# A change to a kernel

A Trainium2 kernel in Tile for eight cores. Each change is traced through the code before it is run; then its result is given, and at the end why.

## The inputs

From the reference program:

~~~python
D_MODEL = 1024
BATCH = 1
SEQ = 1024
DEPTH = 1
N_MIXERS = 2
EXPAND = 2
D_INNER = EXPAND * D_MODEL
SSD_HEAD_DIM = 64
SSD_HEADS = D_INNER // SSD_HEAD_DIM
SSD_GROUPS = 8
SSD_STATE = 128
SSD_CONV = 5
SSD_CHUNK = 128
CONV_DIM = D_INNER + 2 * SSD_GROUPS * SSD_STATE
SSD_IN = D_INNER + CONV_DIM + 2 * SSD_HEADS
POOL_WINDOWS = (2, 4, 8, 16)
POOL_GROUPS = len(POOL_WINDOWS)
POOL_GROUP_DIM = D_INNER // POOL_GROUPS
POOL_IN = 2 * D_INNER
EPS = 1e-6
DT_MIN = 1e-3
DT_MAX = 1e-1
kernel_name = "bidir_ssd_pool_hybrid"
_drawn_inputs = setup_float32
def setup_float32(seed: int = 0) -> dict:
    key = jax.random.key(0)
    ks = jax.random.split(key, 20)
    n_ssd = len(range(0, DEPTH, N_MIXERS))
    n_pool = DEPTH - n_ssd
    f32 = jnp.float32
    x = jax.random.normal(ks[0], (BATCH, SEQ, D_MODEL), f32)
    norm_w = 1.0 + 0.02 * jax.random.normal(ks[1], (DEPTH, D_MODEL), f32)
    ssd_w_in = jax.random.normal(ks[2], (n_ssd, D_MODEL, SSD_IN), f32) * D_MODEL ** -0.5
    ssd_conv_w = jax.random.normal(ks[3], (n_ssd, SSD_CONV, CONV_DIM), f32) * SSD_CONV ** -0.5
    ssd_conv_b = 0.02 * jax.random.normal(ks[4], (n_ssd, CONV_DIM), f32)
    dt0 = jnp.exp(jax.random.uniform(ks[5], (n_ssd, 2, SSD_HEADS), f32,
                                     math.log(DT_MIN), math.log(DT_MAX)))
    ssd_dt_bias = dt0 + jnp.log(-jnp.expm1(-dt0))
    ssd_a_log = jnp.log(jax.random.uniform(ks[6], (n_ssd, 2, SSD_HEADS), f32, 1.0, 16.0))
    ssd_d = 1.0 + 0.1 * jax.random.normal(ks[7], (n_ssd, SSD_HEADS), f32)
    ssd_norm_w = 1.0 + 0.02 * jax.random.normal(ks[8], (n_ssd, D_INNER), f32)
    ssd_w_out = jax.random.normal(ks[9], (n_ssd, D_INNER, D_MODEL), f32) * D_INNER ** -0.5
    pool_w_in = jax.random.normal(ks[10], (n_pool, D_MODEL, POOL_IN), f32) * D_MODEL ** -0.5
    pool_mix_w = jax.random.normal(ks[11], (n_pool, POOL_GROUPS, POOL_GROUP_DIM, POOL_GROUP_DIM),
                                   f32) * POOL_GROUP_DIM ** -0.5
    pool_scale = 1.0 + 0.1 * jax.random.normal(ks[12], (n_pool, D_INNER), f32)
    pool_w_out = jax.random.normal(ks[13], (n_pool, D_INNER, D_MODEL), f32) * D_INNER ** -0.5
    final_norm_w = 1.0 + 0.02 * jax.random.normal(ks[14], (D_MODEL,), f32)
    return {"x": x, "norm_w": norm_w,
            "ssd_w_in": ssd_w_in, "ssd_conv_w": ssd_conv_w, "ssd_conv_b": ssd_conv_b,
            "ssd_dt_bias": ssd_dt_bias, "ssd_a_log": ssd_a_log, "ssd_d": ssd_d,
            "ssd_norm_w": ssd_norm_w, "ssd_w_out": ssd_w_out,
            "pool_w_in": pool_w_in, "pool_mix_w": pool_mix_w, "pool_scale": pool_scale,
            "pool_w_out": pool_w_out, "final_norm_w": final_norm_w}
def setup_float32(seed=0):
    import zlib
    import numpy as np
    out = dict(_drawn_inputs(seed))
    spreads = {}
    factors = {}
    for name, (base, spread) in spreads.items():
        noise = np.random.default_rng([zlib.crc32(name.encode()), seed]).standard_normal(out[name].shape)
        drawn = base * np.exp(spread * noise) if base else spread * noise
        out[name] = __import__('jax').numpy.asarray(drawn.astype(out[name].dtype))
    for name, factor in factors.items():
        out[name] = (out[name] * factor).astype(out[name].dtype)
    return out
def setup_inputs():
    return {k: jnp.asarray(v).astype(jnp.bfloat16) for k, v in setup_float32(0).items()}
~~~

## The kernel

This version passes the check below.

~~~python
from concourse import mybir
import concourse.bass as bass
from concourse.kernels.custom_comms.operand import get_peer_info
from concourse.libnrt import PhysicalAddress, logical_to_physical_core_id
ALL = ("core_a", "core_b", "hbm")
BF = mybir.dt.bfloat16
F32 = mybir.dt.float32
AF = mybir.ActivationFunctionType
OP = mybir.AluOpType
EPS = 1e-6
GROUPS = [list(range(8))]
def input_shard_spec():
    return {
        "ssd_w_out": (None, ALL, None),
        "ssd_norm_w": (None, ALL),
        "final_norm_w": (ALL,),
        "ssd_d": (None, ALL),
        "ssd_dt_bias": (None, None, ALL),
        "ssd_a_log": (None, None, ALL),
    }
def core_at(arm, rank):
    logical = arm.logical - arm.logical % 8 + rank
    return PhysicalAddress.from_phys(logical_to_physical_core_id(logical, arm.node_id_4), node_id=arm.node_id_4)
class Banks:
    def __init__(self, pool, banks):
        self.pool, self.banks, self.n = pool, banks, 0
    def tile(self, shape, dtype, name):
        b = self.banks[self.n % len(self.banks)]
        self.n += 1
        return self.pool.tile(shape, dtype, name=name, tag=f"bank{b}")
def kernel(tc, ins, outs):
    nc = tc.nc
    V, G, S, T, SP = nc.vector, nc.gpsimd, nc.scalar, nc.tensor, nc.sync
    x, win, wout = ins["x"], ins["ssd_w_in"], ins["ssd_w_out"]
    convw, convb = ins["ssd_conv_w"], ins["ssd_conv_b"]
    out = outs[0]
    LNEXP = "natural_log_exp_and_others"
    order = [3, 4, 2, 5, 1, 6, 0, 7]
    forder = [0, 7, 1, 6, 2, 5, 3, 4]
    ck = lambda c: slice(128 * c, 128 * c + 128)
    with (
        tc.sbuf_pool(name="const", bufs=1) as cp,
        tc.sbuf_pool(name="big", bufs=1) as bp,
        tc.sbuf_pool(name="work", bufs=3) as wp,
        tc.sbuf_pool(name="row", bufs=2) as qp,
        tc.psum_pool(name="ps", bufs=1) as ps_pool,
        tc.manual_schedule(),
    ):
        pA, pC = Banks(ps_pool, range(5)), Banks(ps_pool, range(5, 8))
        pO, pY, pP = Banks(ps_pool, [0]), Banks(ps_pool, [1, 2]), Banks(ps_pool, [3, 4])
        ident = cp.tile([128, 128], BF, name="ident")
        masks = cp.tile([128, 2, 128], BF, name="masks")
        smask = cp.tile([128, 2, 128], BF, name="smask")
        ones = cp.tile([128, 128], BF, name="ones")
        epst = cp.tile([128, 1], F32, name="epst")
        nrm = cp.tile([8, 128], BF, name="nrm")
        snrm = cp.tile([2, 128], BF, name="snrm")
        prm = cp.tile([6, 4, 128], BF, name="prm")
        dtb = cp.tile([128, 8], BF, name="dtb")
        alog = cp.tile([128, 8], BF, name="alog")
        drow = cp.tile([128, 4], BF, name="drow")
        xT = bp.tile([128, 8, 1024], BF, name="xT", tag="xT")
        xTn = bp.tile([128, 8, 1024], BF, name="xTn", tag="xTn")
        Wbc = bp.tile([128, 8, 2, 128], BF, name="Wbc", tag="Wbc")
        Wx = bp.tile([128, 8, 256], BF, name="Wx", tag="Wx")
        Wz = bp.tile([128, 8, 256], BF, name="Wz", tag="Wz")
        Wdt64 = bp.tile([128, 8, 2, 32], BF, name="Wdt64")
        Wdt = bp.tile([128, 8, 2, 4], BF, name="Wdt")
        xres = bp.tile([128, 8, 128], BF, name="xres")
        wo = bp.tile([128, 2, 1024], BF, name="wo")
        fnw = bp.tile([128, 128], BF, name="fnw")
        def xload(eng, k):
            eng.dma_start(out=xT[:, k, :], in_=x[0, :, ck(k)], transpose=True)
        V.memset(ones[:], 1.0)
        V.memset(epst[:], EPS)
        mhalf = cp.tile([128, 1], F32, name="mhalf")
        V.memset(mhalf[:], -0.5)
        def tri(dst, op, pat, mult):
            G.affine_select(out=dst, in_=ones[:], pattern=[[pat, 128]], compare_op=op, fill=0.0,
                            base=0, channel_multiplier=mult)
        wv_ = win[0].rearrange("(k p) c -> p k c", p=128)
        wbc_ = win[0, :, 4096:6144].rearrange("(k p) (b c) -> p k b c", p=128, b=2)
        S.preload_act_table_set(LNEXP)
        for k in range(8):
            xload(SP, k)
        G.dma_start(out=nrm[0:8, :], in_=ins["norm_w"][0].rearrange("(k p) -> k p", p=128))
        pid_g = G.partition_id()
        tri(ident[:], OP.is_equal, -1, 1)
        for k in range(0, 8, 2):
            G.dma_start(out=Wx[:, k:k + 2], in_=wv_[:, k:k + 2, bass.ds(pid_g * 256 + 2048, 256)])
        G.dma_start(out=Wdt64[:], in_=wv_[:, :, 6144:6208].rearrange("p k (d j) -> p k d j", d=2))
        G.dma_start(out=prm[0:5, 0:2, :], in_=convw[0, :, 2048:4096].rearrange("k (b c) -> k b c", b=2)[:, :, bass.ds(pid_g * 128, 128)])
        G.dma_start(out=prm[0:5, 2:4, :], in_=convw[0, :, bass.ds(pid_g * 256, 256)].rearrange("k (t p) -> k t p", p=128))
        G.dma_start(out=prm[5:6, 0:2, :], in_=convb[:, 2048:4096].rearrange("k (b c) -> k b c", b=2)[:, :, bass.ds(pid_g * 128, 128)])
        G.dma_start(out=prm[5:6, 2:4, :], in_=convb[:, bass.ds(pid_g * 256, 256)].rearrange("k (t p) -> k t p", p=128))
        for q, (o, pt, mu) in enumerate(((OP.is_ge, 1, -1), (OP.is_ge, -1, 1))):
            tri(masks[:, q, :], o, pt, mu)
        for q, (o, pt, mu) in enumerate(((OP.is_gt, -1, 1), (OP.is_gt, 1, -1))):
            tri(smask[:, q, :], o, pt, mu)
        pid_s = SP.partition_id()
        SP.dma_start(out=dtb[:], in_=ins["ssd_dt_bias"][0].flatten().unsqueeze(0).to_broadcast([128, 8]))
        SP.dma_start(out=alog[:], in_=ins["ssd_a_log"][0].flatten().unsqueeze(0).to_broadcast([128, 8]))
        SP.dma_start(out=drow[:], in_=ins["ssd_d"][:].to_broadcast([128, 4]))
        SP.dma_start(out=snrm[:], in_=ins["ssd_norm_w"][0].rearrange("(k p) -> k p", p=128))
        SP.dma_start(out=fnw[:], in_=ins["final_norm_w"][:].unsqueeze(0).to_broadcast([128, 128]))
        SP.dma_start(out=wo[:], in_=wout[0].rearrange("(k p) e -> p k e", p=128))
        SP.dma_start(out=xres[:], in_=x[0, :, bass.ds(pid_s * 128, 128)].rearrange("(c p) e -> p c e", p=128))
        pre = [bp.tile([128, 1028], BF, name=f"pre{t}") for t in range(4)]
        for t in range(4):
            G.memset(pre[t][:, 0:2], 0.0)
            G.memset(pre[t][:, 1026:1028], 0.0)
        warm = pC.tile([128, 128], F32, name="warm")
        for _ in range(34):
            T.matmul(warm[:], ones[:], ones[:], start=True, stop=True)
        nps = pC.tile([128, 8], BF, name="nps")
        T.transpose(nps[:], nrm[:], ident[0:8, 0:8])
        ncol = cp.tile([128, 8], F32, name="ncol")
        V.tensor_copy(ncol[:], nps[:])
        G.tensor_copy(Wdt[:], Wdt64[:, :, :, bass.ds(pid_g * 4, 4)])
        for j in range(2):
            G.dma_start(out=Wbc[:, :, j], in_=wbc_[:, :, j, bass.ds(pid_g * 128, 128)])
        hall = bp.tile([128, 8, 8, 130], BF, name="hall")
        G.dma_start(out=Wz[:], in_=wv_[:, :, bass.ds(pid_g * 256, 256)])
        G.memset(hall[:].bitcast(F32), 0.0)
        accX = {i: pA.tile([128, 512], F32, name=f"accX{i}") for i in (2, 3, 0, 1)}
        dtps = pC.tile([128, 8, 8], F32, name="dtps")
        ssp = pC.tile([128, 8], F32, name="ssp")
        pcol = cp.tile([128, 4, 6], F32, name="pcol")
        pcolb = cp.tile([128, 4, 6], BF, name="pcolb")
        dgw = bp.tile([128, 4, 5, 128], BF, name="dgw", tag="dgw")
        aneg = cp.tile([128, 8], F32, name="aneg")
        sqs = {}
        def dtmm(k):
            for c in range(8):
                T.matmul(dtps[:, c, :], xTn[:, k, ck(c)], Wdt[:, k].rearrange("p a b -> p (a b)"),
                         start=(k == 0 and c == 0), stop=(k == 7), skip_group_check=True)
        def ssmm(k):
            for c in range(8):
                T.matmul(ssp[:, c:c + 1], sqs[k][:, ck(c)], ones[:, 0:1],
                         start=(k == 0 and c == 0), stop=(k == 6), skip_group_check=True)
        for k in range(8):
            sqs[k] = qp.tile([128, 1024], BF, name="sq", tag="sq", bufs=6)
            S.activation(sqs[k][:], xT[:, k, :], AF.Square)
            V.tensor_scalar(xTn[:, k, :], xT[:, k, :], ncol[:, k:k + 1], None, OP.mult)
            if k % 2 == 0 and k >= 2:
                V.tensor_tensor(sqs[k - 2][:], sqs[k - 2][:], sqs[k - 1][:], OP.add)
            for t in range(2):
                for h in range(2):
                    T.matmul(accX[2 * t + h][:], Wx[:, k, 128 * t:128 * t + 128], xTn[:, k, 512 * h:512 * h + 512],
                             start=(k == 0), stop=(k == 7))
            if k % 2 and k >= 3:
                ssmm(k - 3)
        V.tensor_tensor(sqs[6][:], sqs[6][:], sqs[7][:], OP.add)
        for k in range(3):
            dtmm(k)
        ssmm(6)
        for k in range(3, 8):
            dtmm(k)
        rl = cp.tile([128, 8], F32, name="rl")
        rlb = cp.tile([128, 8], BF, name="rlb")
        S.activation(aneg[:], alog[:], AF.Exp)
        V.tensor_scalar(aneg[:], aneg[:], -1.0, None, OP.mult)
        S.activation(rl[:], ssp[:], AF.Ln, scale=1.0 / 1024, bias=epst[:])
        S.activation(rl[:], rl[:], AF.Exp, scale=-0.5)
        V.tensor_copy(rlb[:], rl[:])
        def evac_pre(t, h, ps):
            V.tensor_tensor(pre[t][:, 2 + 512 * h:2 + 512 * h + 512], ps[:], rbc[:, 512 * h:512 * h + 512], OP.mult)
        def bcproj(t, h):
            a = pA.tile([128, 512], F32, name="accbc")
            for k in range(8):
                T.matmul(a[:], Wbc[:, k, t, :], xTn[:, k, 512 * h:512 * h + 512],
                         start=(k == 0), stop=(k == 7))
            return a
        v = cp.tile([128, 8, 8], F32, name="v")
        av = cp.tile([128, 8, 8], F32, name="av")
        dt = cp.tile([128, 8, 8], F32, name="dt")
        dA = cp.tile([128, 8, 8], F32, name="dA")
        ahi = cp.tile([128, 8, 8], BF, name="ahi")
        alo = cp.tile([128, 8, 8], BF, name="alo")
        V.tensor_tensor(v[:], dtps[:], rl[:].unsqueeze(2).to_broadcast([128, 8, 8]), OP.mult)
        V.tensor_tensor(v[:], v[:], dtb[:].unsqueeze(1).to_broadcast([128, 8, 8]), OP.add)
        V.scalar_tensor_tensor(av[:], v[:], -1.0, v[:], OP.mult, OP.max)
        rbc = bp.tile([128, 1024], F32, name="rbc")
        for h in range(2):
            rps = pC.tile([128, 4, 128], F32, name="rps")
            for j in range(4):
                T.matmul(rps[:, j, :], rlb[:, 4 * h + j:4 * h + j + 1].to_broadcast([128, 128]), ident[:], start=True, stop=True)
            (S.copy if h == 0 else V.tensor_copy)(rbc[:, 512 * h:512 * h + 512], rps[:].rearrange("p a b -> p (a b)"))
        pps = pC.tile([128, 4, 6], BF, name="pps")
        for t in range(4):
            T.transpose(pps[:, t, :], prm[:, t, :], ident[0:6, 0:6])
        V.tensor_copy(pcol[:], pps[:])
        V.tensor_copy(pcolb[:], pps[:])
        S.activation(av[:], av[:], AF.Exp, scale=-1.0)
        S.activation(av[:], av[:], AF.Ln, bias=1.0)
        V.scalar_tensor_tensor(dt[:], v[:], 0.0, av[:], OP.max, OP.add)
        V.tensor_tensor(dA[:], dt[:], aneg[:].unsqueeze(1).to_broadcast([128, 8, 8]), OP.mult)
        V.tensor_copy(ahi[:], dA[:])
        V.tensor_tensor(alo[:], dA[:], ahi[:], OP.subtract)
        evac_pre(3, 0, accX[2])
        evac_pre(3, 1, accX[3])
        ax = {0: bcproj(0, 0)}
        scol = cp.tile([128, 2], F32, name="scol")
        res = {}
        Ps = {}
        def re_build(c, eng):
            r = bp.tile([128, 2, 4, 128], BF, name=f"RE{c}", tag=f"M{c}")
            eng.tensor_tensor(r[:], masks[:].unsqueeze(2).to_broadcast([128, 2, 4, 128]),
                              ahi[:, c, :].rearrange("p (d h) -> p d h", d=2).unsqueeze(3).to_broadcast([128, 2, 4, 128]),
                              OP.mult)
            res[c] = r
        eps = {}
        def decay_mm(c, pool=pC):
            r = res[c]
            ep = pool.tile([128, 512], F32, name="ep")
            T.matmul(ep[:], smask[:, 0, :], r[:, 0].rearrange("p h l -> p (h l)"), start=True, stop=False)
            T.matmul(ep[:], smask[:, 1, :], r[:, 1].rearrange("p h l -> p (h l)"), start=False, stop=True)
            eps[c] = ep
        def decay_exp(c):
            P = bp.tile([128, 4, 128], BF, name=f"P{c}")
            S.activation(P[:].rearrange("p h l -> p (h l)"), eps[c][:], AF.Exp)
            Ps[c] = P
        smp = pC.tile([128, 192], F32, name="smp")
        sme = cp.tile([128, 192], F32, name="sme")
        wv = cp.tile([128, 8, 4, 4], F32, name="wv")
        decx = bp.tile([128, 6, 8, 64], BF, name="decx")
        xs = {}
        def decays():
            for q, (lt, j0) in enumerate(((masks[:, 0, :], 0), (masks[:, 1, :], 4), (smask[:, 0, :], 0), (smask[:, 1, :], 4))):
                o = smp[:, 32 * q:32 * q + 32].rearrange("p (c h) -> p c h", h=4)
                T.matmul(o, lt, ahi[:, :, j0:j0 + 4], start=True, stop=False)
                T.matmul(o, lt, alo[:, :, j0:j0 + 4], start=False, stop=True)
            dco = smp[:, 128:192].rearrange("p (i j) -> p i j", j=8)
            T.matmul(dco[:, :, 0:4], ones[:], ahi[:, :, 0:4], start=True, stop=False)
            T.matmul(dco[:, :, 0:4], ones[:], alo[:, :, 0:4], start=False, stop=True)
            for i in range(8):
                T.matmul(dco[:, i, 4:8], ones[:], ahi[:, 7 - i, 4:8], start=True, stop=False)
                T.matmul(dco[:, i, 4:8], ones[:], alo[:, 7 - i, 4:8], start=False, stop=True)
            S.activation(sme[:], smp[:], AF.Exp)
        def xs_expand(c, copy):
            w_ = bp.tile([128, 4, 4, 64], BF, name=f"xs{c}")
            copy(w_[:], wv[:, c].unsqueeze(3).to_broadcast([128, 4, 4, 64]))
            xs[c] = w_
        def dec_expand(i):
            G.tensor_copy(decx[:, i - 1], sme[:, 128 + 8 * i:136 + 8 * i].unsqueeze(2).to_broadcast([128, 8, 64]))
        def dgwb(t):
            G.tensor_tensor(dgw[:, t], ident[:].unsqueeze(1).to_broadcast([128, 5, 128]),
                            pcolb[:, t, 0:5].unsqueeze(2).to_broadcast([128, 5, 128]), OP.mult)
        evac_pre(2, 0, accX[0])
        evac_pre(2, 1, accX[1])
        cva = [bp.tile([128, 1024], BF, name=f"cva{k}") for k in range(5)]
        def tap(k, eng):
            src, w = pre[3][:, k:k + 1024], pcol[:, 3, k:k + 1]
            if eng is S:
                S.activation(cva[k][:], src, AF.Copy, scale=w)
            else:
                V.tensor_scalar(cva[k][:], src, w, None, OP.mult)
        for t in (2, 0, 1):
            dgwb(t)
        decays()
        ax[1] = bcproj(0, 1)
        tap(1, S)
        tap(3, S)
        for k in (0, 2, 4):
            tap(k, V)
        G.tensor_copy(wv[:, :, 0:2, :], dt[:].rearrange("p c (d h) -> p c d h", d=2))
        G.tensor_tensor(wv[:, :, 2:4, :], dt[:].rearrange("p c (d h) -> p c d h", d=2),
                        sme[:, 64:128].rearrange("p (d c h) -> p c d h", d=2, h=4), OP.mult)
        V.tensor_tensor(cva[0][:], cva[0][:], cva[2][:], OP.add)
        V.tensor_tensor(cva[0][:], cva[0][:], cva[4][:], OP.add)
        evac_pre(0, 0, ax[0])
        evac_pre(0, 1, ax[1])
        for k in (1, 3):
            V.tensor_tensor(cva[0][:], cva[0][:], cva[k][:], OP.add)
        for i in range(4):
            xs_expand(forder[i], G.tensor_copy)
        for i in range(1, 7):
            dec_expand(i)
        for n in range(2, 5):
            re_build(order[n], G)
        for i in (6, 7):
            xs_expand(forder[i], G.tensor_copy)
        act = bp.tile([128, 4, 1024], BF, name="act")
        cpss = {}
        def conv(t, h):
            cps = pA.tile([128, 512], F32, name="cps")
            for k in range(5):
                T.matmul(cps[:], dgw[:, t, k, :], pre[t][:, 512 * h + k:512 * h + k + 512],
                         start=(k == 0), stop=(k == 4))
            cpss[t, h] = cps
        cvc = [bp.tile([128, 512], BF, name=f"cvc{k}") for k in range(5)]
        def conv_c1():
            for k in range(5):
                V.tensor_scalar(cvc[k][:], pre[1][:, 512 + k:1024 + k], pcol[:, 1, k:k + 1], None, OP.mult)
            for a, b in ((0, 1), (2, 3), (0, 2), (0, 4)):
                V.tensor_tensor(cvc[a][:], cvc[a][:], cvc[b][:], OP.add)
            cpss[1, 1] = cvc[0]
        def silu(t, h):
            S.activation(act[:, t, 512 * h:512 * h + 512], cpss[t, h][:], AF.Silu, bias=pcol[:, t, 5:6])
        BT, CT = act[:, 0, :], act[:, 1, :]
        Drow = drow[:].unsqueeze(2).to_broadcast([128, 4, 64])
        Bn = bp.tile([128, 8, 128], BF, name="Bn", tag="Wbc")
        cbs = bp.tile([128, 8, 128], BF, name="cbs")
        cbm = bp.tile([128, 8, 2, 128], BF, name="cbm")
        zt = bp.tile([128, 8, 256], BF, name="zt", tag="Wx")
        xd = bp.tile([128, 8, 4, 64], BF, name="xd")
        Hs = bp.tile([128, 8, 512], BF, name="Hs")
        Pm, zps, xns = {}, {}, {}
        def bnat(h):
            bps = pC.tile([128, 4, 128], BF, name="bps")
            for j in range(4):
                T.transpose(bps[:, j, :], BT[:, ck(4 * h + j)], ident[:])
            S.copy(Bn[:, 4 * h:4 * h + 4, :], bps[:])
        def cbmat(h):
            cb = pC.tile([128, 4, 128], F32, name="cb")
            for j in range(4):
                T.matmul(cb[:, j, :], BT[:, ck(4 * h + j)], CT[:, ck(4 * h + j)], start=True, stop=True)
            S.copy(cbs[:, 4 * h:4 * h + 4, :], cb[:])
        def cbmask(h):
            V.tensor_tensor(cbm[:, 4 * h:4 * h + 4], cbs[:, 4 * h:4 * h + 4, :].unsqueeze(2).to_broadcast([128, 4, 2, 128]),
                            masks[:].unsqueeze(1).to_broadcast([128, 4, 2, 128]), OP.mult)
        def mix(c):
            m = bp.tile([128, 2, 4, 128], BF, name=f"M{c}", tag=f"M{c}")
            V.tensor_tensor(m[:], Ps[c][:].unsqueeze(1).to_broadcast([128, 2, 4, 128]),
                            cbm[:, c].unsqueeze(2).to_broadcast([128, 2, 4, 128]), OP.mult)
            Pm[c] = m
        def zproj(n):
            zp = pA.tile([128, 256], F32, name="zp")
            for k in range(8):
                T.matmul(zp[:], xTn[:, k, ck(order[n])], Wz[:, k, :], start=(k == 0), stop=(k == 7))
            zps[n] = zp
        def zsilu(n):
            c = order[n]
            S.activation(zt[:, c, :], zps[n][:], AF.Silu, scale=rl[:, c:c + 1])
        def xscale(c):
            xps = pC.tile([128, 2, 128], BF, name="xps")
            for t in range(2):
                T.transpose(xps[:, t, :], act[:, 2 + t, ck(c)], ident[:])
            xn = bp.tile([128, 256], BF, name=f"xn{c}")
            S.copy(xn[:], xps[:].rearrange("p a b -> p (a b)"))
            V.tensor_tensor(
                xs[c][:], xn[:].rearrange("p (h q) -> p h q", h=4).unsqueeze(1).to_broadcast([128, 4, 4, 64]),
                xs[c][:], OP.mult)
            xns[c] = xn
        def dscale(c):
            G.tensor_tensor(xd[:, c], xns[c][:].rearrange("p (h q) -> p h q", h=4), Drow, OP.mult)
        def state(i, bank=pA):
            sp = bank.tile([128, 512], F32, name="sp")
            T.matmul(sp[:, 0:256], Bn[:, i, :], xs[i][:, 2].rearrange("p h q -> p (h q)"), start=True, stop=True)
            T.matmul(sp[:, 256:512], Bn[:, 7 - i, :], xs[7 - i][:, 3].rearrange("p h q -> p (h q)"), start=True, stop=True)
            if i == 0:
                S.copy(Hs[:, 1, :], sp[:])
            else:
                tmp = wp.tile([128, 512], BF, name="tmp", tag="tmp")
                V.tensor_tensor(tmp[:], Hs[:, i, :], decx[:, i - 1].rearrange("p a b -> p (a b)"), OP.mult)
                V.tensor_tensor(Hs[:, i + 1, :], tmp[:], sp[:], OP.add)
        conv(2, 0)
        silu(2, 0)
        conv(2, 1)
        silu(2, 1)
        re_build(order[0], V)
        re_build(order[1], V)
        ax[2] = bcproj(1, 0)
        sps = pC.tile([128, 2], BF, name="sps")
        T.transpose(sps[:], snrm[:], ident[0:2, 0:2])
        V.tensor_copy(scol[:], sps[:])
        for t in range(2):
            V.tensor_scalar(wo[:, t, :], wo[:, t, :], scol[:, t:t + 1], None, OP.mult)
        S.activation(act[:, 3, :], cva[0][:], AF.Silu, bias=pcol[:, 3, 5:6])
        xs_expand(forder[4], S.copy)
        conv(0, 0)
        xscale(0)
        xscale(7)
        silu(0, 0)
        evac_pre(1, 0, ax[2])
        conv(0, 1)
        silu(0, 1)
        xscale(1)
        xscale(6)
        xs_expand(forder[5], S.copy)
        ax[3] = bcproj(1, 1)
        bnat(0)
        bnat(1)
        evac_pre(1, 1, ax[3])
        conv_c1()
        zproj(0)
        zsilu(0)
        state(0)
        xscale(2)
        xscale(5)
        conv(1, 0)
        silu(1, 0)
        state(1)
        silu(1, 1)
        xscale(3)
        xscale(4)
        zproj(1)
        zsilu(1)
        state(2)
        cbmat(0)
        cbmat(1)
        zproj(2)
        zsilu(2)
        zproj(3)
        zsilu(3)
        state(3)
        for n in range(2):
            dscale(order[n])
        re_build(order[5], G)
        for n in range(2, 4):
            dscale(order[n])
        re_build(order[6], G)
        for n in range(4, 6):
            dscale(order[n])
        re_build(order[7], G)
        for n in range(6, 8):
            dscale(order[n])
        cbmask(0)
        cbmask(1)
        zproj(4)
        zsilu(4)
        zproj(5)
        zsilu(5)
        zproj(6)
        zsilu(6)
        zproj(7)
        zsilu(7)
        S.preload_act_table_set(LNEXP)
        state(4)
        state(5)
        yT = bp.tile([128, 8, 2, 128], BF, name="yT", tag="Wz")
        part = bp.tile([128, 8, 8, 128], BF, name="part", tag="xTn")
        recv = bp.tile([128, 8, 8, 128], BF, name="recv", tag="xT")
        hs = bp.tile([128, 8, 130], BF, name="hs")
        pieces = [(n, 1) for n in range(8)]
        G.memset(hs[:, :, 129:130], 0.0)
        hss = cp.tile([128, 8], F32, name="hss")
        st = {}
        def stA(n, bank=pO):
            c = order[n]
            yo = bank.tile([128, 2, 4, 64], F32, name="yo")
            lo, hi = (0 if c > 0 else 1), (2 if c < 7 else 1)
            if c > 0:
                T.matmul(yo[:, 0].rearrange("p h q -> p (h q)"), CT[:, ck(c)], Hs[:, c, 0:256], start=True, stop=True)
            if c < 7:
                T.matmul(yo[:, 1].rearrange("p h q -> p (h q)"), CT[:, ck(c)], Hs[:, 7 - c, 256:512], start=True, stop=True)
            tt = wp.tile([128, 2, 4, 64], BF, name="tt", tag="tt")
            ev = sme[:, 0:64].rearrange("p (d c h) -> p c d h", d=2, h=4)[:, c]
            V.tensor_tensor(tt[:, lo:hi], yo[:, lo:hi], ev[:, lo:hi].unsqueeze(3).to_broadcast([128, hi - lo, 4, 64]), OP.mult)
            adds = [tt[:, d] for d in range(lo, hi)]
            if 2 <= n < 6:
                u = wp.tile([128, 4, 64], BF, name="u", tag="u")
                G.tensor_tensor(u[:], tt[:, 0], tt[:, 1], OP.add)
                adds = [u[:]]
            adds.append(xd[:, c])
            st[n] = adds
        def stM(n):
            c = order[n]
            yp = pY.tile([128, 256], F32, name="yp")
            for d in range(2):
                for h in range(4):
                    T.matmul(yp[:, 64 * h:64 * h + 64], Pm[c][:, d, h, :], xs[c][:, d, h, :],
                             start=(d == 0 and h == 0), stop=False, skip_group_check=True)
            st[n] = (st[n], yp)
        def stB(n):
            c = order[n]
            adds, yp = st[n]
            for a in adds[::-1]:
                T.matmul(yp[:], ident[:], a.rearrange("p h q -> p (h q)"), start=False, stop=(a is adds[0]), skip_group_check=True)
            yg = wp.tile([128, 256], BF, name="yg", tag="yg")
            V.tensor_tensor(yg[:], yp[:], zt[:, c, :], OP.mult)
            st[n] = yg
        def stS(n):
            yg = st[n]
            ysq = wp.tile([128, 256], BF, name="ysq", tag="ysq")
            ss = wp.tile([128, 1], F32, name="ss", tag="ss")
            S.activation(ysq[:], yg[:], AF.Square, accum_out=ss[:])
            G.tensor_scalar(ss[:], ss[:], 1.0 / 256, EPS, OP.mult, OP.add)
            G.tensor_tensor(ss[:], ss[:], mhalf[:], OP.pow)
            st[n] = (yg, ss)
        def stC(n):
            yg, ss = st[n]
            ytp = pC.tile([128, 2, 128], BF, name="ytp")
            for t in range(2):
                T.transpose(ytp[:, t, :], yg[:, 128 * t:128 * t + 128], ident[:])
            S.copy(yT[:, n], ytp[:])
        def stD(n, e):
            pp = pP.tile([128, 4, 128], F32, name="pp")
            for t in range(2):
                T.matmul(pp[:].rearrange("p r e -> p (r e)"), yT[:, n, t, :], wo[:, t, 512 * e:512 * e + 512], start=(t == 0), stop=(t == 1))
            return pp
        def evac(n, e, pp):
            yg, ss = st[n]
            if e == 0 or n in (1, 3, 5):
                S.activation(part[:, n, 4 * e:4 * e + 4, :], pp[:], AF.Copy, scale=ss[:])
            else:
                V.tensor_scalar(part[:, n, 4 * e:4 * e + 4, :], pp[:], ss[:], None, OP.mult)
        def hsum(q):
            n0, m = pieces[q]
            hp = pC.tile([128, m, 128], F32, name="hp")
            for j in range(m):
                T.matmul(hp[:, j, :], ident[:], xres[:, order[n0 + j], :], start=(j == 0), stop=False, skip_group_check=True)
            for r in range(8):
                T.matmul(hp[:], ident[:], recv[:, n0:n0 + m, r, :], start=False, stop=(r == 7), skip_group_check=True)
            V.tensor_tensor(hs[:, n0, 0:128], hp[:, 0], fnw[:], OP.mult)
            hsq = wp.tile([128, 128], BF, name="hsq", tag="hsq")
            S.activation(hsq[:], hp[:, 0], AF.Square, accum_out=hss[:, q:q + 1])
            S.copy(hs[:, q, 128:129], hss[:, q:q + 1])
        fss = {}
        def finA(q0, q1):
            fs = wp.tile([128, q1 - q0], F32, name=f"fs{q0}", tag="fs")
            V.reduce_sum(fs[:], hall[:, :, q0:q1, 128:129].rearrange("p r q o -> p q (r o)"), axis=mybir.AxisListType.X)
            S.activation(fs[:], fs[:], AF.Ln, scale=1.0 / 1024, bias=epst[:])
            S.activation(fs[:], fs[:], AF.Exp, scale=-0.5)
            for q in range(q0, q1):
                fss[q] = fs[:, q - q0:q - q0 + 1]
        def finB(q, eng=None):
            c = order[q]
            ob = bp.tile([128, 8, 128], BF, name=f"ob{c}", tag=f"xs{c}")
            if eng is S:
                S.activation(ob[:], hall[:, :, q, 0:128], AF.Copy, scale=fss[q])
            else:
                V.tensor_scalar(ob[:], hall[:, :, q, 0:128], fss[q], None, OP.mult)
            SP.dma_start(out=out[0, ck(c), :], in_=ob[:].rearrange("p r e -> p (r e)"))
        with tc.collective(replica_groups=GROUPS, shared_outs=[recv[:], hall[:]], sems=16) as cc:
            def gp(n):
                dst = recv[:, n:n + 1]
                inc = cc.remote_dma_broadcast_einops(dst, part[:, n:n + 1], remote_sem=cc.sems[n],
                                                     rearrange="R p j S e -> S p j R e")
                cc.wait_inc(cc.sems[n], inc, acquire=[dst])
            def gh(q0, q1):
                for arm in tc.SwitchCoreId([mybir.EngineType.Pool]):
                    dst = core_at(arm, 0)
                    cc.remote_dma(hall[:, arm.logical % 8, q0:q1, :], hs[:, q0:q1, :], remote_sem=cc.sems[8 + q0],
                                  pid=dst.pnc, routing_id=dst.rid, dma_engine_mask=get_peer_info(arm.pa, dst).peer_dma_mask)
                    if arm.logical % 8 == 0:
                        inc = sum(get_peer_info(core_at(arm, r), dst).peer_dma_mask.bit_count() for r in range(8))
                        cc.wait_inc(cc.sems[8 + q0], inc, acquire=[hall[:, :, q0:q1]])
            def decay(n, **kw):
                decay_mm(order[n], **kw)
                decay_exp(order[n])
            for n in range(3):
                decay(n)
            mix(order[0])
            mix(order[1])
            stA(0)
            decay(3, pool=pP)
            stA(1, pP)
            decay(4)
            stM(0)
            decay(5)
            for m in range(9):
                if 0 < m < 7:
                    stA(m + 1)
                if m < 7:
                    stM(m + 1)
                if m < 8:
                    stB(m)
                if m < 6:
                    mix(order[m + 2])
                if m == 2:
                    state(6, pC)
                if m >= 1:
                    evac(m - 1, 0, stD(m - 1, 0))
                if m < 8:
                    stS(m)
                if m >= 1:
                    pp = stD(m - 1, 1)
                if m < 8:
                    stC(m)
                if m < 2:
                    decay(m + 6)
                if m >= 1:
                    evac(m - 1, 1, pp)
                if m == 8:
                    gh(0, 4)
                if m >= 1:
                    gp(m - 1)
                if m >= 3:
                    hsum(m - 3)
            gh(4, 6)
            finA(0, 4)
            finB(0)
            hsum(6)
            gh(6, 7)
            finB(1)
            hsum(7)
            gh(7, 8)
            finB(2)
            finB(3, S)
            finA(4, 6)
            finB(4)
            finB(5, S)
            finA(6, 7)
            finB(6)
            finA(7, 8)
            finB(7)
~~~

## The check

Each version is built for the chip and then run in the instruction-level simulator with its race detector on. The run must end, and the outputs must be finite and agree with the reference within bounds. A version can fail by a data race, a semaphore race, a deadlock, NaN or inf, wrong values, a read of memory that it has not written, or a refusal by the build. The simulator fills memory that was never written with NaN and refuses most reads of bytes that still belong to an earlier tile. Tile gives a tile its slot at its first write; tiles of one tag take their slots in the order in which the code first writes them, while other ready work may be reordered; a deadlock over slots is found when the kernel is built.

## Change 1, to the kernel above

~~~diff
--- before.py
+++ after.py
@@ -433,8 +433,6 @@
         recv = bp.tile([128, 8, 8, 128], BF, name="recv", tag="xT")
         hs = bp.tile([128, 8, 130], BF, name="hs")
         pieces = [(n, 1) for n in range(8)]
-        G.memset(hs[:, :, 129:130], 0.0)
-        hss = cp.tile([128, 8], F32, name="hss")
         st = {}
         def stA(n, bank=pO):
             c = order[n]
@@ -504,14 +502,13 @@
                 T.matmul(hp[:], ident[:], recv[:, n0:n0 + m, r, :], start=False, stop=(r == 7), skip_group_check=True)
             V.tensor_tensor(hs[:, n0, 0:128], hp[:, 0], fnw[:], OP.mult)
             hsq = wp.tile([128, 128], BF, name="hsq", tag="hsq")
-            S.activation(hsq[:], hp[:, 0], AF.Square, accum_out=hss[:, q:q + 1])
-            S.copy(hs[:, q, 128:129], hss[:, q:q + 1])
+            S.activation(hsq[:], hp[:, 0], AF.Square, accum_out=hs[:, q, 128:130].bitcast(F32))
         fss = {}
         def finA(q0, q1):
             fs = wp.tile([128, q1 - q0], F32, name=f"fs{q0}", tag="fs")
-            V.reduce_sum(fs[:], hall[:, :, q0:q1, 128:129].rearrange("p r q o -> p q (r o)"), axis=mybir.AxisListType.X)
-            S.activation(fs[:], fs[:], AF.Ln, scale=1.0 / 1024, bias=epst[:])
-            S.activation(fs[:], fs[:], AF.Exp, scale=-0.5)
+            V.reduce_sum(fs[:], hall[:, :, q0:q1, 128:130].bitcast(F32).rearrange("p r q o -> p q (r o)"), axis=mybir.AxisListType.X)
+            V.tensor_scalar(fs[:], fs[:], 1.0 / 1024, EPS, OP.mult, OP.add)
+            V.tensor_scalar(fs[:], fs[:], -0.5, None, OP.pow)
             for q in range(q0, q1):
                 fss[q] = fs[:, q - q0:q - q0 + 1]
         def finB(q, eng=None):
@@ -572,25 +569,28 @@
                     decay(m + 6)
                 if m >= 1:
                     evac(m - 1, 1, pp)
-                if m == 8:
-                    gh(0, 4)
                 if m >= 1:
                     gp(m - 1)
+                if m == 6:
+                    gh(0, 2)
+                if m == 7:
+                    gh(2, 4)
+                    finA(0, 2)
                 if m >= 3:
                     hsum(m - 3)
             gh(4, 6)
-            finA(0, 4)
             finB(0)
+            finB(1)
+            finA(2, 4)
             hsum(6)
             gh(6, 7)
-            finB(1)
+            finB(2)
+            finB(3)
             hsum(7)
             gh(7, 8)
-            finB(2)
-            finB(3, S)
             finA(4, 6)
             finB(4)
-            finB(5, S)
+            finB(5)
             finA(6, 7)
             finB(6)
             finA(7, 8)
~~~

### Trace

1. The hunks in order.
 - Hunk 1 drops `G.memset(hs[:, :, 129:130], 0.0)` and the tile `hss` (const pool).
 - Hunk 2, `hsum`: `accum_out` becomes `hs[:, q, 128:130].bitcast(F32)`, and the S copy goes.
 - Hunk 2, `finA`: it reads `hall[..., 128:130]` as F32, and two V `tensor_scalar` replace Ln and Exp on S.
 - Hunk 3: `gh(0, 4)` at m=8 splits into `gh(0, 2)` at m=6 and `gh(2, 4)` at m=7, each after `gp(m - 1)`. `finA(0, 2)` enters at m=7, and `finA(2, 4)` follows `finB(1)`.
 - Hunk 3: `finB(3)` and `finB(5)` move from S to V. Touched: semaphores 8 and 10, tag `fs`, the V, S and Pool queues.

2. Does any name or byte lose its writer? `hss` appeared only in the two replaced lines of `hsum`, so nothing dangles. A piece of `hs` is 130 bf16, or 260 bytes. V writes `hs[:, n0, 0:128]`, bytes 0 to 255. The accumulator write covers bytes 256 to 259, including column 129. With `pieces = [(n, 1) ...]`, n0 equals q, so the two writes form the same piece. Every byte that `gh` sends is written.

3. Is the F32 view aligned and legal? In `hs`, piece q's view starts at byte 260q + 256: 256 for q=0, 1036 for q=3, 2076 for q=7, all multiples of 4. The row is 2080 bytes, or 520 fp32. In `hall` an r step is 1040 bf16, or 520 fp32; a q step is 65 fp32; the offset is 64. Two adjacent bf16 become one fp32, so the slice is [128, 8, m, 1], and the rearrange to `p q (r o)` yields [128, m, 8]. The reduction gives [128, m], which matches `fs` for m=2 and m=1. The Trainium skill asks that an operand start at a multiple of its element size, and these starts do. The tile is already viewed as F32 by `G.memset(hall[:].bitcast(F32), 0.0)`.

4. Does the accumulator add to stale bytes? `hss` had no memset and `ss` in `stS` has none, and both received `accum_out` as a complete sum. `hs` gets the same [128, 1] fp32 shape, so no seed is missing. S and V both read `hp[:, 0]`, as before the change, with Tile ordering same-bank pairs. fp32 accumulation is not low precision.

5. Is each gather issued after its data? The loop calls `hsum(m - 3)`: m=3 writes piece 0, m=4 piece 1, m=5 piece 2, m=6 piece 3, m=7 piece 4, m=8 piece 5. `gh(0, 2)` at m=6 precedes `hsum(3)` but needs only pieces 0 and 1. `gh(2, 4)` at m=7 precedes `hsum(4)` and needs pieces 2 and 3, the later from m=6. `gh(4, 6)` follows the loop, after piece 5. All sources come earlier in the code, so Tile sees a read after a write each time.

6. Do the semaphores still count separately? `gp` uses 0 to 7. `gh` uses `8 + q0`: 8, 10, 12, 14 and 15, within `sems=16` and none repeated. The expected `inc` is the sum over eight peers of their mask bit counts for one `remote_dma` each, independent of the piece count. Each semaphore is met by its own gather only.

7. Can the earlier waits close a cycle? `gh` waits only on rank 0. Suppose its Pool stalls at m=6 in `gh(0, 2)`. The peers must reach their own `gh(0, 2)`, behind their `gp(0)` to `gp(5)`. Their PE up to that point has needed `hsum(0)`, `hsum(1)` and `hsum(2)`, hence `gp(0)` to `gp(2)` from rank 0. Even a blocking `gp(5)` wait needs only rank 0's `gp(5)`, issued just before. For `gh(2, 4)`, peers need `hsum(3)` and so `gp(3)`, plus Pool work through `gp(6)`; rank 0 issued `gp(6)` first.
 Next, V on rank 0 stalls in `finA(0, 2)` at m=7. It holds back `hsum(4)` and the m=8 work, but peers need nothing of rank 0 beyond `gp(6)` to send those gathers. No cycle forms.

8. Does `finA` read before arrival? `finA(0, 2)` follows `gh(0, 2)`, whose `acquire=[hall[:, :, q0:q1]]` covers the columns read. `finA(2, 4)` follows `gh(2, 4)`. `finB(0)` and `finB(1)` read pieces 0 and 1, both covered by semaphore 8; `finB(2)` and `finB(3)` are covered by semaphore 10. Remote writes of pieces 2 and 3 may land during `finA(0, 2)`, but their bytes start at 520 in each rank's row, and the read ends at 519. On the other ranks `hall` stays at its memset zeros: mean 0, plus EPS, to the power -0.5 is 1000, finite, and times zero is zero.

9. Slots of tag `fs`: five tiles on three buffers. The order is (0,2), (2,4), (4,6), (6,7), (7,8). Tile four reuses the first slot, whose readers `finB(0)` and `finB(1)` stand earlier. Tile five reuses the second, whose readers `finB(2)` and `finB(3)` stand earlier too. No allocation waits on a later reader. Space shrinks by `hss`.

10. Are the new V operations legal? `V.tensor_scalar(fs[:], fs[:], 1.0 / 1024, EPS, OP.mult, OP.add)` has two fp32 immediates. The single-op form with `None` is used elsewhere on V. `OP.pow` appears in the passing code only on Pool, as `G.tensor_tensor(ss[:], ss[:], mhalf[:], OP.pow)`; the Trainium skill does not say whether the Vector ALU has pow. This stays a small open risk of refusal. The value matches: exp(-0.5 ln(s/1024 + EPS)) equals (s/1024 + EPS)^-0.5. A Vector statistic used as the next operation's scalar needs a semaphore, by the skill's DRAIN warning; Tile adds it.

11. Can the fp32 low half look like a bf16 NaN? The `remote_dma` moves `hs` as bf16, so a low half with exponent bits all ones is such a pattern. The copy is bitwise, and only `finA` consumes those columns, as F32; `finB` reads `0:128`. No arithmetic treats them as bf16. Whether a finiteness check inspects DMA payloads is not shown, which leaves a small risk of E.

12. Do the engine moves disturb anything? `finB(3)` and `finB(5)` go from S Copy to V multiply with the same pointer scalar and output tag. Later S work loses Ln and Exp and needs only Square and Copy.

13. Weighing: no certain fault was found. The riskiest new access is the early `finA(0, 2)` read of `hall`, closed by `cc.wait_inc(cc.sems[8 + q0], inc, acquire=[hall[:, :, q0:q1]])`. Behind it stand pow on V and the NaN-like low halves. The forecast is that the version will pass.

Verdict before the run: it passes the check (chance of passing: 77 in 100).

### Result

The version produced NaN or inf.

~~~text
concourse.bass_interp.WorkerFailure: Worker process crashed during simulation: 3 (exit code 1), 4 (exit code 1), 5 (exit code 1), 6 (exit code 1), 7 (exit code 1)
Worker 3 raised bass_rust.NonfiniteError: hs_832 has 3 nan elements, 0.009014423076923078%
(The other workers' errors are in this exception's `raised`, and on stderr.)
~~~

## Trying a fix

Step 11 found this fault. In the message, `hs_832` has 3 nan elements; with the printed 0.009014423076923078% that gives 33280 elements, 128 × 2 × 130, a two-piece `remote_dma` source read as bf16. The repair must send those bytes as F32.

~~~diff
--- before.py
+++ after.py
@@ -529,5 +529,5 @@
                 for arm in tc.SwitchCoreId([mybir.EngineType.Pool]):
                     dst = core_at(arm, 0)
-                    cc.remote_dma(hall[:, arm.logical % 8, q0:q1, :], hs[:, q0:q1, :], remote_sem=cc.sems[8 + q0],
+                    cc.remote_dma(hall[:, arm.logical % 8, q0:q1, :].bitcast(F32), hs[:, q0:q1, :].bitcast(F32), remote_sem=cc.sems[8 + q0],
                                   pid=dst.pnc, routing_id=dst.rid, dma_engine_mask=get_peer_info(arm.pa, dst).peer_dma_mask)
                     if arm.logical % 8 == 0:
~~~

Each piece becomes 65 fp32 words with the same bytes and 4-byte-aligned starts. The last word is the finite sum. In the other 64 the upper half is a finite bf16, so the fp32 exponent is not all ones. The semaphore, peers and masks stay. The main risk is that the remote transfer refuses or mismatches a bitcast view of the shared tile; an ordering fault in the earlier gathers may also still be hidden. Chance of passing: 80 in 100.

The patched version stopped with an error in the simulator.

~~~text
concourse.bass_interp.WorkerFailure: Worker process crashed during simulation: 2 (exit code 1), 3 (exit code 1), 4 (exit code 1), 5 (exit code 1), 7 (exit code 1), 8 (exit code 1)
Worker 2 raised NotImplementedError: DVE TensorScalarPtr wait:S[DVE_88]>=113 out=[dt.float32@fs0_2398_set:[[2, 128], [1, 2]]] in=[dt.float32@fs0_2398_set:[[2, 128], [1, 2]], -0.5] op0=AluOpType.pow reverse0=False op1=AluOpType.bypass reverse1=False apply_transpose=False is_tensor_scalar_addr=False is_scalar_tensor_tensor=False is_tensor_tensor_scan=False negate_second_output=False  update:S[DVE_88]++1 layer=timed_kernel: pow has no VectorE implementation on trn2 (neuron-cc rejects it); use GpSimd
(The other workers' errors are in this exception's `raised`, and on stderr.)
~~~

### A second try, on top of the first

The run shows the first fault gone: no NaN report is printed, and worker 2 has reached `finA(0, 2)`, whose tile is `fs0_2398`. Another fault it hid now shows, the one step 10 left open. The message names a VectorE TensorScalarPtr with op0 pow, scalar -0.5 and a free dimension of 2. That is `V.tensor_scalar(fs[:], fs[:], -0.5, None, OP.pow)`, which change 1 put in place of Ln and Exp on S. It has no VectorE implementation on trn2, and the message points to GpSimd. The same line serves all five `finA` calls; `stS` already runs its pow on Pool. The repair must move only the pow to Pool, in the form `stS` uses, with `mhalf` broadcast over one or two columns. `fs` lies in SBUF, which Pool can reach.

~~~diff
--- before.py
+++ after.py
@@ -509,5 +509,5 @@
             V.reduce_sum(fs[:], hall[:, :, q0:q1, 128:130].bitcast(F32).rearrange("p r q o -> p q (r o)"), axis=mybir.AxisListType.X)
             V.tensor_scalar(fs[:], fs[:], 1.0 / 1024, EPS, OP.mult, OP.add)
-            V.tensor_scalar(fs[:], fs[:], -0.5, None, OP.pow)
+            G.tensor_tensor(fs[:], fs[:], mhalf[:].to_broadcast([128, q1 - q0]), OP.pow)
             for q in range(q0, q1):
                 fss[q] = fs[:, q - q0:q - q0 + 1]
~~~

Pool pow with `mhalf` is already proven for one column; two columns need only the broadcast. The new risk is that rank 0's Pool queue stalls in `finA(0, 2)` before `gp(7)`. Peers need rank 0's `gp(0)` and `gp(1)` for pieces 0 and 1, and its `gp(2)` for the `hsum(2)` ahead on PE; all are already issued, so no cycle forms. Later calls follow every `gp`. A hidden race in the early gathers remains possible. Chance of passing: 86 in 100.

The patched version passed the check.

The pass confirms both patches together; the patched version was not run on a chip. The F32 send moves the same bytes and only quiets the check, while the Pool pow cures its fault. That pow now stands on Pool ahead of `gp(7)`, and V gives it up. Neither "must" is strict: rounding to bf16, or Ln and Exp on S, would do. The run between the patches printed one worker's error alone, so it is the pass that shows the first fault gone.

## Why change 1 failed

The checker judges a DMA source in the dtype of the view sent; the element count in the first message and the pass with the F32 send bear this out. Before the change, `S.copy(hs[:, q, 128:129], hss[:, q:q + 1])` rounded the sum to bf16 and column 129 was zeroed.

On a chip a copy moves these bytes unchanged and `finA` reads them as F32, so only the checker objects.

VectorE has no pow; Ln and Exp on S had avoided it.

The trace in hindsight. Step 11 reached the mechanism, then let it go with "No arithmetic treats them as bf16" and "Whether a finiteness check inspects DMA payloads is not shown". The stated check fails NaN or inf and does not limit this to the outputs. The count was never made: 128 sums per piece on each core, over eight pieces and eight cores, at about one chance in 256, makes a hit nearly certain. Step 13 then ranked the low halves last, behind the early `finA(0, 2)` read and pow on V.

Step 10 called pow on V "a small open risk of refusal". It was a second fault: the simulator refused it once a worker reached `finA(0, 2)`, and the patched version moves it to Pool. The passing code used pow only there, which was reason to weigh the move to V higher.

Step 7 also erred: it let the Pool stall in `gh`. `cc.wait_inc` by default executes nothing; later accesses to the `acquire=` buffers wait. Its finding of no cycle is not contradicted.

To carry over. When a change packs fp32 values into a bf16 tile by `bitcast`, check under which dtype each later read, a remote send included, sees the halves, and estimate how many low halves will look like NaN or inf. When a change puts an operation on another engine, confirm that this engine has it.
